# A change to a kernel

A Trainium2 kernel in Tile. Each change is traced through the code before it is run; then its result is given, and at the end why.

## The inputs

From the reference program:

~~~python
D_MODEL = 1024
BATCH = 1
SEQ = 256
DEPTH = 1
CTX_LEN = 256
GRID_W = 64
EPS = 1e-6
ATT_HEADS = 8
ATT_KV_HEADS = 2
ATT_GROUP = ATT_HEADS // ATT_KV_HEADS
HEAD_DIM = 128
ROPE_PAIRS_PER_AXIS = HEAD_DIM // 4
ROPE_THETA = 10000.0
Q_BLOCK = 128
GLA_HEADS = 4
GLA_DK = 64
GLA_DV = 128
GLA_RANK = 16
GLA_TAU = 16.0
GLA_CHUNK = 64
HY_WIDTH = 512
HY_ORDER = 2
HY_BANDS = 16
HY_EMB = 1 + 2 * HY_BANDS
HY_FFN = 64
HY_DECAY_SLOW = -math.log(1e-2) / 1.5
HY_DECAY_FAST = -math.log(1e-2) / 0.3
N_EXPERTS = 16
N_GROUPS = 4
EXPERTS_PER_GROUP = N_EXPERTS // N_GROUPS
TOP_K = 2
D_EXPERT = 512
N_BRANCH = 3
ATT_Q_W = ATT_HEADS * HEAD_DIM
ATT_KV_W = ATT_KV_HEADS * HEAD_DIM
GLA_K_W = GLA_HEADS * GLA_DK
GLA_V_W = GLA_HEADS * GLA_DV
KV_SPLITS = (ATT_KV_W, ATT_KV_W, GLA_K_W, GLA_V_W, 2 * GLA_RANK)
REST_SPLITS = (ATT_Q_W, GLA_K_W, GLA_V_W, 3 * HY_WIDTH, N_BRANCH * D_MODEL)
N_KV_COLS = sum(KV_SPLITS)
N_IN = N_KV_COLS + sum(REST_SPLITS)
DEPTH_2 = 2
PLE_DIM = 256
def setup_inputs(seed=0):
    out = dict(first_inputs(seed))
    for name, value in second_inputs(seed + 1).items():
        if name != "x":
            out[name + "_2"] = value
    return out
def setup_inputs(seed=0):
    import zlib
    import numpy as np
    out = dict(_drawn_inputs(seed))
    spreads = {}
    factors = {'q_norm_g': 8.0,
     'k_norm_g': 8.0,
     'gla_ba': 8.0,
     'gla_norm_g': 5.134,
     'hy_conv_b': 4.454,
     'hy_pos_b1': 8.0,
     'hy_sin_freq': 8.0,
     'hy_pos_b2': 5.719,
     'hy_decay': 2.85,
     'ab_q_norm_2': 8.0,
     'ab_kv_norm_2': 8.0,
     'c_subln_2': 8.0,
     'ffn_conv_b_2': 8.0}
    for name, (base, spread) in spreads.items():
        noise = np.random.default_rng([zlib.crc32(name.encode()), seed]).standard_normal(out[name].shape)
        drawn = base * np.exp(spread * noise) if base else spread * noise
        out[name] = jnp.asarray(drawn.astype(out[name].dtype))
    for name, factor in factors.items():
        out[name] = (out[name] * factor).astype(out[name].dtype)
    return out
~~~

## The kernel

This version passes the check below. Parts that the changes do not touch are left out, as marked.

~~~python
import math
from contextlib import ExitStack
import numpy as np
import concourse.bass as bass
import concourse.tile as tile
from concourse import mybir
F32 = mybir.dt.float32
F32R = mybir.dt.float32r
I32 = mybir.dt.int32
AF = mybir.ActivationFunctionType
OP = mybir.AluOpType
AX = mybir.AxisListType.X
PSUM = bass.MemoryType.PSUM
N = 256
D = 1024
CAP = 64
N_EXP = 16
ALPHA = 4 ** 0.25
LAMBDA_INIT = 0.8 - 0.6 * math.exp(-0.3)
FF = 2816
CGROUPS = {
    "base": "ident ones pick up ones16 slots prio invf_a invf_b",
# ... lines 23 to 29 left out
def shape_constants():
# ... lines 31 to 33 left out
    same = (s // 64) == (t // 64)
# ... lines 35 to 44 left out
    one["pick"] = np.tile(s % 32 == 0, (1, 128))
# ... lines 46 to 49 left out
    one["slots"] = np.tile(np.arange(64)[None, :] / 16, (128, 2))
    one["prio"] = np.tile((16 - np.arange(16))[None, :], (128, 1))
# ... lines 52 to 79 left out
    for nm, rot in (("invf_a", 16), ("invf_b", 32)):
        e = np.arange(0, rot, 2, dtype=f32) / f32(rot)
        one[nm] = np.tile((f32(1) / (f32(500000.0) ** e).astype(f32)).astype(f32)[None, :], (128, 1))
# ... lines 83 to 88 left out
    cols, groups, at, n = {}, {}, [], 0
# ... lines 90 to 99 left out
CCOLS, CSPAN, CDATA, CMASK = shape_constants()
def pack(w, kt, cols):
    k, m = w.shape
    v = w.reshape(k // (128 * kt), kt, 128, m // cols, cols)
    return np.ascontiguousarray(v.transpose(3, 0, 2, 1, 4)).reshape(-1, 128, kt * cols)
def feat(v):
    return np.ascontiguousarray(v.reshape(-1, 128).T)
def lay_out(I):
# ... lines 108 to 140 left out
    for i in range(2):
# ... lines 142 to 146 left out
        out[f"p{i}"] = np.ascontiguousarray(I["p_2"][i, 0].T)
    par = {
        "c": np.stack([feat(I["c"][0]), feat(I["c_ctx"])], 2).reshape(128, 16),
        "b_mod1": feat(I["b_mod"][0, :2048]),
        "norm1_g": feat(I["norm1_g"][0]),
        "conv_w": np.stack([feat(I["hy_conv_w"][0, j]) for j in range(3)], 1).reshape(128, 36),
        "conv_b": feat(I["hy_conv_b"][0]),
        "subln": feat(I["c_subln_2"][0]),
        "router_w": I["router_w"].reshape(8, 128, 16).transpose(1, 0, 2).reshape(128, 128),
    }
    for i in range(2):
        par[f"fconv_w{i}"] = np.stack([feat(I["ffn_conv_w_2"][i, j]) for j in range(3)], 1).reshape(128, 66)
        par[f"fconv_b{i}"] = feat(I["ffn_conv_b_2"][i])
        for k in ("ln_mix", "ln_ffn"):
            par[f"{k}_g{i}"] = feat(I[f"{k}_g_2"][i])
            par[f"{k}_b{i}"] = feat(I[f"{k}_b_2"][i])
    out["par"] = np.ascontiguousarray(np.concatenate([par[k] for k, _ in PAR], 1))
    out["pos_w1"], out["pos_w2"], out["pos_w3"] = I["hy_pos_w1"][0], I["hy_pos_w2"][0], I["hy_pos_w3"][0]
    out["pos_v"] = np.ascontiguousarray(np.stack([I["hy_pos_b1"][0], I["hy_pos_b2"][0], I["hy_sin_freq"][0]], 1))
    out["decay"] = I["hy_decay"].reshape(1, 2048)
    out["skip"] = I["hy_skip"].reshape(1, 1024)
    out["wa2"], out["ba"] = I["gla_wa2"][0].reshape(32, 256), I["gla_ba"].reshape(1, 512)
    out["b_mod2"] = I["b_mod"][:, 2048:]
    og = np.concatenate([np.arange(1, 128, 2), np.arange(0, 128, 2)])
    kg, qg = I["k_norm_g"][0], I["q_norm_g"][0]
    out["row_a"] = np.concatenate([kg[eo], kg[og], qg[eo], qg[og]])[None]
    out["gla_g"] = I["gla_norm_g"]
    out["row_b"] = np.concatenate([I["router_b"], I["ab_q_norm_2"][0], I["ab_kv_norm_2"][0]])[None]
    out["lam"] = I["c_lambda_2"].reshape(1, 256)
    out["norm2_g"] = I["norm2_g"]
    out["pos"] = I["positions_2"].reshape(2, 128).T
    for i in range(2):
        for k in ("ln_mix", "ln_ffn"):
            out[f"{k}_gb{i}"] = np.ascontiguousarray(np.concatenate([I[f"{k}_g_2"][i], I[f"{k}_b_2"][i]]))[None]
    return {k: np.ascontiguousarray(v) for k, v in out.items()}
PAR = [("c", 16), ("b_mod1", 16), ("norm1_g", 8), ("conv_w", 36), ("conv_b", 12), ("router_w", 128), ("subln", 1)]
for _i in range(2):
    PAR += [(f"fconv_w{_i}", 66), (f"fconv_b{_i}", 22)]
    for _k in ("ln_mix", "ln_ffn"):
        PAR += [(f"{_k}_g{_i}", 8), (f"{_k}_b{_i}", 8)]
ROW_A = [("kg", 128), ("kgs", 128), ("qg", 128), ("qgs", 128)]
ROW_B = [("router_b", 16), ("ab_q_g", 384), ("ab_kv_g", 256)]
def offsets(spec):
    out, n = {}, 0
    for k, w in spec:
        out[k] = slice(n, n + w)
        n += w
    return out, n
PCOLS, NPAR = offsets(PAR)
ROWS = {"row_a": offsets(ROW_A), "row_b": offsets(ROW_B)}
def stream_order():
    o = []
    def add(name, lo, hi, kt, cols, cut="k"):
        for i in range(lo, hi):
            o.append((name, i, kt, cols, cut))
    add("mod1", 0, 8, 1, 2048, None)
    add("w_kv", 0, 2, 4, 512)
    add("w_aq", 0, 4, 4, 512)
    add("w_gkq", 0, 2, 4, 512)
    add("w_gv", 0, 2, 4, 512)
    add("w_ga", 0, 1, 8, 32, "")
    m2 = 0
    for b in range(3):
        for j in range(4):
            add("w_brg", 4 * (2 - b) + j, 4 * (2 - b) + j + 1, 8, 256, "c")
            if b:
                add("mod2", m2, m2 + 1, 1, 2048, None)
                m2 += 1
            if b == 1 and j == 1:
                add("w_gog", 0, 2, 4, 512)
        if b == 0:
            add("w_br_att", 0, 4, 8, 256, "c")
            add("w_hyu", 0, 6, 8, 256, "c")
        else:
            for j in range(2):
                add("w_br_gla" if b == 1 else "w_br_hy", j, j + 1, 4, 512, "c")
                add("mod2", m2, m2 + 2, 1, 2048, None)
                m2 += 2
    add("w_out", 0, 4, 2, 1024, "c")
    for e in range(N_EXP + 1):
        if e < N_EXP:
            add("moe_gu", 4 * e, 4 * e + 4, 2, 1024, None)
        if e:
            add("moe_down", 2 * e - 2, 2 * e, 2, 1024, None)
    add("ab_c", 0, 4, 4, 336)
    add("ab_a", 0, 6, 4, 512)
    add("ab_q", 0, 2, 3, 384, "3")
    add("ab_kv", 0, 1, 2, 1024)
    add("ab_out", 0, 4, 2, 1024, "c")
    for i in range(2):
        if i:
            for n in range(4):
                add("c_qk", 2 * n, 2 * n + 2, 4, 512)
                add("c_v", n, n + 1, 8, 256)
            add("c_out", 0, 4, 2, 1024, "c")
        add(f"ple_proj{i}", 0, 1, 2, 1024)
        for j in range(11):
            add(f"ffn_gate{i}", j, j + 1, 8, 256, "c")
            add(f"ffn_up{i}", j, j + 1, 8, 256, "c")
            if j in range(1, 10):
                add(f"ffn_down{i}", j - 1, j, 2, 1024)
        add(f"ffn_down{i}", 9, 11, 2, 1024)
        add(f"ple_gate{i}", 0, 4, 4, 512)
    return o
BUFS = {"u8": 19, "u4": 8, "u2": 6, "u1": 3, "uh": 4, "us": 7}
RAW = {None: 3, "mod1": 8, "moe_gu": 9, "moe_down": 9}
PIECES = {"k": 2, "c": 2, "3": 3, "": 1}
AHEAD = {None: 3}
NEAR = 4
class Clocked:
    now = {"P": 0.0, "S": 0.0, "V": 0.0}
    there, last = {}, 0.0
    def __init__(self, engine, kind):
        self.engine, self.kind = engine, kind
    def __getattr__(self, name):
# ... lines 262 to 287 left out
    def __init__(self):
        self.jobs = []
    def add(self, gen):
        self.jobs.append([gen, max(Clocked.now["S"], Clocked.now["V"]) + 0.15])
        return gen
    def step(self):
        job = self.jobs[0]
        Clocked.last = 0.0
        if next(job[0], self) is self:
            self.jobs.pop(0)
        job[1] = Clocked.last + 0.15
    def tick(self):
        if self.jobs and Clocked.now["P"] >= self.jobs[0][1]:
            self.step()
    def finish(self, g):
        while any(j[0] is g for j in self.jobs):
            self.step()
def program(ctx, tc, A, out, dump=None):
# ... lines 306 to 308 left out
    sb = ctx.enter_context(tc.tile_pool(name="sb", bufs=1))
    pp = ctx.enter_context(tc.tile_pool(name="pp", bufs=8, space=PSUM))
    V, S, G, P = nc.vector, nc.scalar, nc.gpsimd, nc.tensor
    V, S, P = Clocked(V, "V"), Clocked(S, "S"), Clocked(P, "P")
# ... lines 313 to 315 left out
    def T(shape, name, dt=F32, tag=None):
        n = 4
        for s in shape[1:]:
            n *= s
        if tag is None:
            for t, lim in (("us", 128), ("uh", 512), ("u1", 1024), ("u2", 2048), ("u4", 4096), ("u8", 8192)):
                if n <= lim:
                    tag = t
                    break
        uid[0] += 1
        t = sb.tile(list(shape), dt, tag=tag, bufs=BUFS.get(tag, 1), name=f"{name}{uid[0]}")
        return t
    def T2(shape, name):
        n = 4 * math.prod(shape[1:])
        if n > 4096:
            return T(shape, name + "H", F32R), T(shape, name + "L", F32R)
        t = T([shape[0], 2, *shape[1:]], name, F32R)
        return t[:, 0], t[:, 1]
    def PS(name="ps"):
        uid[0] += 1
        t = pp.tile([128, 512], F32, tag="ps", bufs=8, name=f"{name}{uid[0]}")
        return t
    def mm3(ps, aH, aL, bH, bL, start, stop):
        P.matmul(ps, aH, bH, start=start, stop=False)
        P.matmul(ps, aH, bL, start=False, stop=False)
        P.matmul(ps, aL, bH, start=False, stop=stop)
    def split(h, l, src):
        S.activation(h, src, AF.Copy)
        V.tensor_tensor(l, src, h, op=OP.subtract)
    def bcast(ap, cols):
        return bass.AP(tensor=ap.tensor, offset=ap.offset, ap=[[0, 128], [1, cols]])
    def rsqrt(v, n, tag="us"):
        y = T([128, n], "rs", tag=tag)
        a = T([128, n], "rsa", tag=tag)
        V.tensor_scalar(y.bitcast(I32), v.bitcast(I32), -0.5, 1597463007.0, op0=OP.mult, op1=OP.add)
        for _ in range(3):
            V.tensor_tensor(a, y, y, op=OP.mult)
            V.scalar_tensor_tensor(a, a, -0.5, v, op0=OP.mult, op1=OP.mult)
            V.scalar_tensor_tensor(y, a, 1.5, y, op0=OP.add, op1=OP.mult)
        return y
    order = stream_order()
    pieces = [(i, u) for i, o in enumerate(order) for u in range(PIECES.get(o[4], 1))]
    raws, halves = {}, {}
    pos = {"raw": 0, "split": 0, "take": 0}
    def load(depth=None):
        at = order[pieces[min(pos["take"], len(pieces) - 1)][0]][0]
        while pos["raw"] < len(order) and len(raws) < (depth or RAW.get(at, RAW[None])):
            i = pos["raw"]
            name, b, kt, cols, _ = order[i]
            t = T([128, kt, cols], "raw", tag="u8")
            nc.sync.dma_start(t.rearrange("p k c -> p (k c)"), A[name][b])
            raws[i] = t
            pos["raw"] += 1
    def stream():
        load()
        here = pieces[pos["take"]][0]
        while pos["split"] < len(pieces) and len(halves) <= AHEAD.get(order[here][0], AHEAD[None]):
            i, u = pieces[pos["split"]]
            if i > here + NEAR:
# ... lines 375 to 391 left out
    def take(name, b, u=0):
        i, v = pieces[pos["take"]]
        assert order[i][:2] == (name, b) and u == v, (order[i], v, name, b, u)
        stream()
        pos["take"] += 1
        return halves.pop((i, u)) if order[i][4] is not None else raws.pop(i)
    side = Side()
    def lin_tok(name, first, nk, xs, mts, cols, evac, sub=None, cut=2, hold=0, ready=None):
        ps = {m: PS() for m in mts}
        at, n, kept = 0, nk * cut, []
        def go(m, w, at, last):
            c = sub.get(m, cols) if sub else cols
            kt = w[0].shape[1]
            for k in range(kt):
                h, l = xs(at + k, m)
                mm3(ps[m][:, :c], h, l, w[0][:, k, :c], w[1][:, k, :c], at + k == 0, last and k == kt - 1)
            if last:
                evac(m, ps[m])
            side.tick()
        for i in range(n):
            w = take(name, first + i // cut, i % cut)
            if i == 0 and ready:
                ready(mts[0])
            for m in mts[:1] if i < hold else mts:
                go(m, w, at, i == n - 1)
            if i < hold:
                kept.append((w, at))
            at += w[0].shape[1]
            if i == min(hold, n) - 1:
                for m in mts[1:]:
                    if ready:
                        ready(m)
                    for w, a in kept:
                        go(m, w, a, i == n - 1 and a == kept[-1][1])
                kept = []
    def lin_feat(wh, wl, j, x, ps):
        kt = wh.shape[1]
        c = slice(j * 128, j * 128 + 128)
        for k in range(kt):
            h, l = x(k)
            mm3(ps, wh[:, k, c], wl[:, k, c], h, l, k == 0, k == kt - 1)
    def feat_block(name, b, x, per=1):
        for u in range(2):
            wh, wl = take(name, b, u)
            for j in range(per):
                g = u * per + j
                if g % 2 == 0:
                    ps = PS()
                lin_feat(wh, wl, j, x, ps[:, (g % 2) * 256:(g % 2) * 256 + 256])
                side.tick()
                if g % 2:
                    yield ps
    cg = {}
    def load_consts(g, eng):
        sp = CSPAN[g]
        t = T([128, sp.stop - sp.start], "c_" + g, tag="c_base" if g == "base" else None)
        eng.dma_start(t, A["cdata"][:, sp])
        cg[g] = t
    def C(name):
        g, sl = CCOLS[name]
        return cg[g][:, sl]
    par = T([128, NPAR], "par", tag="par")
# ... lines 454 to 463 left out
    def load_row(name):
        cols, n = ROWS[name]
        t = T([128, n], name)
        S.dma_start(t, bcast(A[name], n))
        for k, c in cols.items():
            rows[k] = t[:, c]
    load_row("row_a")
    stream()
    ident = C("ident")
    def Pc(k):
        return par[:, PCOLS[k]]
    def Rc(k):
        return rows[k]
    st = {}
    def sin_of(dst, src, n, parts):
        k = T([parts, n], "sk")
        r = src
        magic = 12582912.0
        V.tensor_scalar(k, src, 1 / (2 * math.pi), magic, op0=OP.mult, op1=OP.add)
        V.tensor_scalar(k, k, magic, None, op0=OP.subtract)
        for part in turns():
            V.scalar_tensor_tensor(r, k, -part, r, op0=OP.mult, op1=OP.add)
        lim = 3.1415925
        V.tensor_scalar(r, r, lim, -lim, op0=OP.min, op1=OP.max)
        S.activation(dst, r, AF.Sin)
    def hy_filters():
# ... lines 490 to 552 left out
        E_, O_ = [], []
# ... lines 554 to 568 left out
        for w, src, base in ((0, E_, 0), (1, O_, 256)):
# ... lines 570 to 585 left out
    def mod_rows(w, k, ps):
        for j in range(4):
            P.matmul(ps[32 * j:32 * j + 32], cs[:, k], w[:, 0, j * 512:j * 512 + 512], start=k == 0, stop=k == 7)
    xnT = []
    for src in xc:
# ... lines 591 to 635 left out
    def xs_lat_ctx(k, m):
        h, l = hs[m // 2]
        c = slice((m % 2) * 128, (m % 2) * 128 + 128)
        return h[:, k, c], l[:, k, c]
    def by_k(pair):
        return lambda k: (pair[0][:, k], pair[1][:, k])
    def xs_of(pair):
        def f(k, m):
            c = slice(m * 128, m * 128 + 128)
            return pair[0][:, k, c], pair[1][:, k, c]
        return f
# ... lines 647 to 653 left out
    def attention():
        cos2, sin2 = (C(k).rearrange("p (m d) -> p m d", m=2) for k in ("cos2", "sin2"))
        tabs = {}
        for w in "kq":
# ... lines 658 to 660 left out
            tabs[w] = (a, b)
        def rms(src, nh):
            sq = T([128, nh, 128], "sq")
            V.tensor_tensor(sq, src, src, op=OP.mult)
            v = T([128, nh], "v")
            V.tensor_reduce(v, sq, axis=AX, op=OP.add)
            V.tensor_scalar(v, v, 1 / 128, 1e-6, op0=OP.mult, op1=OP.add)
            return rsqrt(v, nh)
        def rope(dst, src, w, m, nh):
            a, b = tabs[w]
            t = T([128, nh, 128], "rt")
            s4 = src.rearrange("p h (t d) -> p h t d", t=2)
            for h2 in range(2):
                V.tensor_tensor(t.rearrange("p h (t d) -> p h t d", t=2)[:, :, h2], s4[:, :, 1 - h2],
                                b[:, m, h2 * 64:h2 * 64 + 64].unsqueeze(1).to_broadcast([128, nh, 64]), op=OP.mult)
            V.tensor_tensor(dst, src, a[:, m].unsqueeze(1).to_broadcast([128, nh, 128]), op=OP.mult)
            V.tensor_tensor(dst, dst, t, op=OP.add)
# ... lines 678 to 715 left out
        def scores(h):
            qH, qL = qT[h // 2]
            for m in range(2):
                banks[h, m] = ps = PS()
                c = slice(m * 128, m * 128 + 128)
                mm3(ps, qH[:, h % 2, c], qL[:, h % 2, c], kTH[:, h // 4], kTL[:, h // 4], True, True)
        def soft(h):
            nb = []
            for m in range(2):
                nb.append(T([128, 1], "nb"))
                V.tensor_reduce(nb[m], banks[h, m], axis=AX, op=OP.max)
                V.tensor_scalar(nb[m], nb[m], rq[m][:, h:h + 1], -1.0, op0=OP.mult, op1=OP.mult)
            for m in range(2):
                e, sm = T([128, 512], "e"), T([128, 1], "sm")
                S.activation(e, banks.pop((h, m)), AF.Exp, bias=nb[m], scale=rq[m][:, h:h + 1], accum_out=sm)
                probs[h, m] = e, sm
        def norm(h):
            for m in range(2):
                e, sm = probs[h, m]
                V.reciprocal(sm, sm)
                V.tensor_scalar(e, e, sm, None, op0=OP.mult)
        def turn(h):
            pt = pts[h] = T([128, 4, 2, 128], "pT")
            for m in range(2):
                ps = PS()
                e, _ = probs.pop((h, m))
                for k in range(4):
                    P.transpose(ps[:, k * 128:k * 128 + 128], e[:, k * 128:k * 128 + 128], ident)
                S.activation(pt[:, :, m], ps.rearrange("p (k t) -> p k t", k=4), AF.Copy)
        def weigh(h):
            ps = PS()
            pt = pts.pop(h).rearrange("p k m t -> p k (m t)")
            g = slice(256 + (h // 4) * 128, 384 + (h // 4) * 128)
            for k in range(4):
                P.matmul(ps[:, :256], kv[:, k, g], pt[:, k], start=k == 0, stop=k == 3)
            if h % 2 == 0:
                pair = T2([128, 2, 256], "ya")
                ya.extend((pair[0][:, a], pair[1][:, a]) for a in range(2))
            split(*ya[h], ps[:, :256])
# ... lines 755 to 771 left out
    def ev_gkq(m, ps):
        if m < 2:
            S.activation(gkq[:, m], ps, AF.Copy)
        else:
            S.activation(cgk[:, m - 2], ps[:, :256], AF.Copy)
# ... lines 777 to 846 left out
        def add_o(h, rows, i, p, lhs, rhs, stop):
            P.matmul(po[h][rows, (2 * i + p) * 128:(2 * i + p) * 128 + 128], lhs, rhs, start=first[h], stop=stop)
            first[h] = False
# ... lines 850 to 945 left out
    def gate_cols():
        gog = T([128, 2, 512], "gog")
        lin_tok("w_gog", 0, 2, xs_of(hs[0]), range(2), 512, lambda m, ps: S.activation(gog[:, m], ps, AF.Copy))
        st["gog"] = gog
# ... lines 950 to 962 left out
    def hyena():
# ... lines 964 to 983 left out
        for o in range(2):
            YH, YL = T2([128, 4, 512], "Y")
# ... lines 986 to 1061 left out
    for b, br in ((2, "att"), (1, "gla"), (0, "hy")):
# ... lines 1063 to 1078 left out
        if br == "hy":
            mH, mL = T2([128, 8, 256], "m")
        per = 2 if br == "att" else 4
        for i in range(8 // per):
            for j, ps in enumerate(feat_block("w_br_" + br, i, ys, per // 2)):
                c = slice(per * i + 2 * j, per * i + 2 * j + 2)
                p2 = ps.rearrange("p (a t) -> p a t", a=2)
# ... lines 1086 to 1099 left out
    def lin_sq(name, xs, evac, before=()):
        ps = {(m, n): PS() for m in range(2) for n in range(2)}
        kept = []
        def go(m, n, q, w):
            for k in range(2):
                h, l = xs(2 * q + k, m)
                mm3(ps[m, n], h, l, w[0][:, k], w[1][:, k], q + k == 0, q + k == 4)
            side.tick()
        for q in range(4):
            if q in before:
                before[q]()
            for n in range(2):
                w = (n, q, take(name, q, n))
                go(0, *w)
                if q > 1:
                    kept.append(w)
                else:
                    go(1, *w)
        evac(0, [ps[0, n] for n in range(2)])
        for w in kept:
            go(1, *w)
        evac(1, [ps[1, n] for n in range(2)])
    load_row("row_b")
    g2n = T([128, D], "g2n")
    S.dma_start(g2n, bcast(A["norm2_g"], D))
    V.scalar_tensor_tensor(scale2, scale2, 1.0, g2n, op0=OP.add, op1=OP.mult)
    x1 = T([128, 2, D], "x1")
# ... lines 1127 to 1131 left out
    def ev_out(m, ps):
# ... lines 1133 to 1139 left out
        V.tensor_scalar(ss, ss, 1 / D, 1e-6, op0=OP.mult, op1=OP.add)
        r = rsqrt(ss, 1)
        h = T([128, D], "h2")
        V.scalar_tensor_tensor(h, x1[:, m], r, scale2, op0=OP.mult, op1=OP.mult)
        V.tensor_tensor(h, h, shift2, op=OP.add)
# ... lines 1145 to 1152 left out
        for k4 in range(2):
# ... lines 1154 to 1160 left out
    def R(shape, name):
        return T(shape, name, tag="us")
# ... lines 1163 to 1166 left out
    V.tensor_scalar(sc, sc, 0.5, 0.5, op0=OP.mult, op1=OP.add)
# ... lines 1168 to 1170 left out
    pr = T([128, 8, 6], "pair")
# ... lines 1172 to 1175 left out
    V.tensor_reduce(gs, pr, axis=AX, op=OP.max)
    def first_max(v, n, prio):
        shape = [128, 2, n]
        mx = R([128, 2], "fm")
        V.tensor_reduce(mx, v, axis=AX, op=OP.max)
        p = R(shape, "fp")
        V.tensor_tensor(p, v, mx.unsqueeze(2).to_broadcast(shape), op=OP.is_equal)
        V.tensor_tensor(p, p, prio.unsqueeze(1).to_broadcast(shape), op=OP.mult)
        V.tensor_reduce(mx, p, axis=AX, op=OP.max)
        V.tensor_tensor(p, p, mx.unsqueeze(2).to_broadcast(shape), op=OP.is_equal)
        return p
# ... lines 1187 to 1190 left out
    V.tensor_tensor(sel, sel, ing, op=OP.mult)
    V.tensor_scalar(ing, ing, big, -big, op0=OP.mult, op1=OP.add)
    V.tensor_tensor(sel, sel, ing, op=OP.add)
# ... lines 1194 to 1197 left out
    V.tensor_tensor(mask, oh1, oh2, op=OP.add)
    V.tensor_tensor(gates, mask, sc, op=OP.mult)
    den = R([128, 2], "den")
    V.tensor_reduce(den, gates, axis=AX, op=OP.add)
    V.reciprocal(den, den)
    V.tensor_tensor(gates, gates, den.unsqueeze(2).to_broadcast(E3), op=OP.mult)
# ... lines 1204 to 1226 left out
            def fetch(k, i):
                t = fw[turn[0] % 3]
                turn[0] += 1
                nc.sync.dma_start(t.rearrange("p k c -> p (k c)"), A["moe_" + k][i])
                return t
# ... lines 1232 to 1256 left out
    V.tensor_scalar(keep, most, float(CAP), None, op0=OP.is_le)
    V.tensor_scalar(gates, gates, keep, None, op0=OP.mult)
# ... lines 1259 to 1266 left out
    def gather(e):
# ... lines 1268 to 1270 left out
                V.tensor_scalar(dp[:, m, a].rearrange("p d s -> p (d s)"), C("slots"), rank[:, m, e + a:e + a + 1],
                                mask[:, m, e + a:e + a + 1], op0=OP.is_equal, op1=OP.mult)
# ... lines 1273 to 1296 left out
        for a in range(2):
            grouped[e + a] = (xg[:, :, a], back[:, a], gsl[:, a:a + 1])
    posi = T([128, 2], "posi", I32)
    S.dma_start(posi, A["pos"])
    posf = T([128, 2], "posf")
    V.tensor_copy(posf, posi)
    rot = {}
    for w, n in (("a", 8), ("b", 16)):
# ... lines 1305 to 1310 left out
        V.tensor_scalar(k, af, 1 / (2 * math.pi), magic, op0=OP.mult, op1=OP.add)
        V.tensor_scalar(k, k, magic, None, op0=OP.subtract)
        for part in turns():
            V.scalar_tensor_tensor(af, k, -part, af, op0=OP.mult, op1=OP.add)
        V.tensor_scalar(af, af, 3.1415925, -3.1415925, op0=OP.min, op1=OP.max)
        c2, s2 = T([128, 2, 2, n], "c2", tag="uh"), T([128, 2, 2, n], "s2", tag="uh")
        S.activation(s2[:, :, 1], ang, AF.Sin)
        V.tensor_scalar(s2[:, :, 0], s2[:, :, 1], -1.0, None, op0=OP.mult)
        S.activation(af, af, AF.Abs)
        V.tensor_scalar(af, af, -1.0, math.pi / 2, op0=OP.mult, op1=OP.add)
        S.activation(c2[:, :, 0], ang, AF.Sin)
        V.tensor_copy(c2[:, :, 1], c2[:, :, 0])
        rot[w] = (c2, s2)
    gated, hids, done = {}, {}, {}
    low, high = slice(0, 64), slice(64, 128)
    def gate_up(e, i, ps):
        w = take("moe_gu", 4 * e + i)
        for k in range(2):
            x = grouped[e][0][:, 2 * i + k]
            for a, q in enumerate((low, high)):
                P.matmul(ps[q], x, w[:, k, a * 512:a * 512 + 512], start=i + k == 0, stop=i + k == 4)
        if i == 3:
            t = T([128, 512], "gu")
            S.activation(t, ps, AF.Copy)
            gated[e] = t
    def hidden(e):
        t = gated.pop(e)
        ps = PS()
        for f in range(4):
            P.transpose(ps[:, f * 128:f * 128 + 128], t[:, f * 128:f * 128 + 128], ident)
        p4 = ps.rearrange("p (f w s) -> p f w s", f=4, w=2)
        hid = T([128, 4, 64], "hid")
        S.activation(hid, p4[:, :, 0], AF.Silu)
        V.tensor_tensor(hid, hid, p4[:, :, 1], op=OP.mult)
        hids[e] = hid
    def down(e):
        hid = hids.pop(e)
        _, back, gsl = grouped.pop(e)
        ps = PS()
        for i in range(2):
            w = take("moe_down", 2 * e + i)
            for k in range(2):
                for a, q in enumerate((low, high)):
                    P.matmul(ps[q], hid[:, 2 * i + k], w[:, k, a * 512:a * 512 + 512], start=i + k == 0, stop=i + k == 2)
        yH, yL = T2([128, 512], "y")
        y = T([128, 512], "y")
        V.scalar_tensor_tensor(y, ps, gsl, g2, op0=OP.mult, op1=OP.mult)
        split(yH, yL, y)
        done[e] = (yH, yL, back)
    def combine(e):
        yH, yL, back = done.pop(e)
        for m in range(2):
            for w, y in enumerate((yH, yL)):
                for n, q in enumerate((low, high)):
                    P.matmul(pa[m][n], back[q, m * 128:m * 128 + 128], y[q], start=False, stop=e == N_EXP - 1 and w == 1)
    side.finish(side.add(gather(0)))
    for e in range(N_EXP + 1):
        if e < N_EXP:
            if e % 2 == 0 and e + 2 < N_EXP:
                nxt = side.add(gather(e + 2))
            ps = PS()
            for i in range(4):
                gate_up(e, i, ps)
                if i == 0 and e > 1:
                    combine(e - 2)
                if i == 1 and e:
                    hidden(e - 1)
                if i > 1:
                    side.tick()
            if e % 2 and e + 1 < N_EXP:
                side.finish(nxt)
        else:
            combine(e - 2)
            hidden(e - 1)
        if e:
            down(e - 1)
    combine(N_EXP - 1)
    x = T([128, 2, D], "x2")
    def sum_x(m):
        for n in range(2):
            c = slice(n * 512, n * 512 + 512)
            if n:
                V.tensor_copy(x[:, m, c], pa[m][n])
            else:
                S.activation(x[:, m, c], pa[m][n], AF.Copy)
    def feat_tile(hl, src, m, nk, affine=None):
        c = slice(m * 128, m * 128 + 128)
        for k4 in range(0, nk, 4):
            w = min(4, nk - k4)
            ps = PS()
            for a in range(w):
                P.transpose(ps[:, a * 128:a * 128 + 128], src[:, m, (k4 + a) * 128:(k4 + a) * 128 + 128], ident)
            v = ps[:, :w * 128].rearrange("p (a t) -> p a t", a=w)
            if affine:
                t = T([128, 4, 128], "aff")
                for a in range(w):
                    k = k4 + a
                    S.activation(t[:, a], v[:, a], AF.Identity, scale=affine[0][:, k:k + 1], bias=affine[1][:, k:k + 1])
                v = t[:, :w]
            split(hl[0][:, k4:k4 + w, c], hl[1][:, k4:k4 + w, c], v)
    def to_feat(src, nk):
        hl = T2([128, nk, 256], "x")
        for m in range(2):
            feat_tile(hl, src, m, nk)
        return hl
    def rope2(v, w, m, nh):
        c2, s2 = rot[w]
        n = c2.shape[3]
        t = T([128, nh, 2, n], "rp", tag="u1")
        v4 = v.rearrange("p h (t n) -> p h t n", t=2)
        for a in range(2):
            V.tensor_tensor(t[:, :, a], v4[:, :, 1 - a], s2[:, m, a].unsqueeze(1).to_broadcast([128, nh, n]), op=OP.mult)
        V.tensor_tensor(v, v, c2[:, m].rearrange("p t n -> p (t n)").unsqueeze(1).to_broadcast([128, nh, 2 * n]), op=OP.mult)
        V.tensor_tensor(v4, v4, t, op=OP.add)
    def soft(ps, scale, e, nb, sm, add=None):
        p2 = ps.rearrange("p (m t) -> p m t", m=2)
        if add is not None:
            V.scalar_tensor_tensor(e, p2, scale, add, op0=OP.mult, op1=OP.add)
            p2, scale = e, 1.0
        V.tensor_reduce(nb, p2, axis=AX, op=OP.max)
        V.tensor_scalar(nb, nb, -scale, None, op0=OP.mult)
        for m in range(2):
            S.activation(e[:, m], p2[:, m], AF.Exp, bias=nb[:, m:m + 1], scale=scale, accum_out=sm[:, m:m + 1])
    def diagonal(r):
        n = r.shape[1]
        d = T([128, n, 128], "diag", tag="u1")
        V.reciprocal(r, r)
        for m in range(n):
            V.tensor_scalar(d[:, m], ident, r[:, m:m + 1], None, op0=OP.mult)
        return d
    def score_pair(get, p):
        banks = [PS(), PS()]
        for m in range(2):
            c = slice(m * 128, m * 128 + 128)
            for a in range(2):
                qh, ql, kh, kl = get(2 * p + a)
                mm3(banks[a][:, m * 256:m * 256 + 256], qh[:, c], ql[:, c], kh, kl, True, True)
        return banks
    def turn_head(e, d=None):
        t = T([128, 2, 256], "pp", tag="u4")
        ps = PS()
        for m in range(2):
            for k in range(2):
                o, i = ps[:, (k * 2 + m) * 128:(k * 2 + m) * 128 + 128], e[:, m, k * 128:k * 128 + 128]
                if d is None:
                    P.transpose(o, i, ident)
                else:
                    P.matmul(o, i, d[:, m], start=True, stop=True)
        S.activation(t, ps.rearrange("p (k t) -> p k t", k=2), AF.Copy)
        return t
    def pair_attention(get, scale, add, v, y, base):
        probs, pts = {}, {}
        yH, yL = y
        def weigh(p):
            ps = PS()
            for k in range(2):
                for a in range(2):
                    c = slice(p * 128 + a * 64, p * 128 + a * 64 + 64)
                    P.matmul(ps[a * 64:a * 64 + 64, :256], v[:, k, c], pts[2 * p + a][:, k], start=k == 0, stop=k == 1)
            split(yH[:, base + p], yL[:, base + p], ps[:, :256])
# ... lines 1471 to 1488 left out
    def load_p(i):
        pt = T([128, 2, 256], "pt")
        S.dma_start(pt, A[f"p{i}"].rearrange("(k p) t -> p k t", p=128))
        hl = T2([128, 2, 256], "p")
        split(*hl, pt)
        return hl
    def ple_proj(i, p):
        o = T([128, 2, D], "pq")
        ws = [take(f"ple_proj{i}", 0, k) for k in range(2)]
        for m in range(2):
            for n in range(2):
                ps = PS("pq")
                for k in range(2):
                    h, l = xs_of(p)(k, m)
                    c = slice(n * 512, n * 512 + 512)
                    mm3(ps, h, l, ws[k][0][:, 0, c], ws[k][1][:, 0, c], k == 0, k == 1)
                S.activation(o[:, m, n * 512:n * 512 + 512], ps, AF.Copy)
        return o
    def mixer_ab(x, evac):
        load_consts("win", S)
        p = load_p(0)
        lnc = C("lnc").rearrange("p (m t) -> p m t", m=2)
        xf = T2([128, 8, 256], "x")
        xs = xs_of(xf)
        def ready(m):
            sum_x(m)
            feat_tile(xf, x, m, 8)
# ... lines 1516 to 1532 left out
        def ev_qk(n, m, ps):
            S.activation(qk[n][:, m], ps, AF.Copy)
            rope2(qk[n][:, m].rearrange("p (h d) -> p h d", h=8)[:, :, :16], "a", m, 8)
# ... lines 1536 to 1545 left out
        def get_a(h):
            q = slice((h % 2) * 64, (h % 2) * 64 + 64)
            return qT[0][q, h // 2], qT[1][q, h // 2], kT[0][q, h // 2], kT[1][q, h // 2]
# ... lines 1549 to 1571 left out
        for t in (qb.rearrange("p m (h d) -> p m h d", h=8), kb):
# ... lines 1573 to 1581 left out
            bT += [h_, l_]
        jb = side.add(pair_attention(lambda h: [t[:, h] for t in bT], 96 ** -0.5, None, vb.rearrange("p m h d -> p m (h d)"), y, 4))
        side.tick()
        side.finish(ja)
        st["p"] = p
        lin_sq("ab_out", xs_of(y), evac, {2: lambda: side.finish(jb)})
        dump("abH", y[0])
    def mixer_c(x, evac):
        xf = T2([128, 8, 256], "x")
        xs = xs_of(xf)
        lam, sg = (lambda t: (t[:, 0:1], t[:, 1:2]))(T([128, 2], "lam"))
        pr = T([128, 2, 64], "lamp")
        lp = T([128, 256], "lamv")
        S.dma_start(lp, bcast(A["lam"], 256))
        lp = lp.rearrange("p (a b d) -> p a b d", a=2, b=2)
        V.tensor_tensor(pr, lp[:, :, 0], lp[:, :, 1], op=OP.mult)
        l2 = T([128, 2], "lam2")
        V.tensor_reduce(l2, pr, axis=AX, op=OP.add)
        S.activation(l2, l2, AF.Exp)
        V.scalar_tensor_tensor(lam, l2[:, 1:2], -LAMBDA_INIT, l2[:, 0:1], op0=OP.add, op1=OP.subtract)
        V.tensor_scalar(sg, Pc("subln"), 1.0 - LAMBDA_INIT, None, op0=OP.mult)
        yH, yL = T2([128, 8, 256], "yc")
        def attention(n, qk, vc):
            def get(j):
                h, q = j // 2, slice((j % 2) * 64, (j % 2) * 64 + 64)
                return qk[0][q, h], qk[1][q, h], qk[0][q, 2 + h], qk[1][q, 2 + h]
            nb, sm = (lambda t: (t[:, 0], t[:, 1]))(T([128, 2, 2, 2, 2], "sm"))
            banks = [ps for h in range(2) for ps in score_pair(get, h)]
            es = [T([128, 2, 2, 256], "pe") for _ in range(2)]
            for j, ps in enumerate(banks):
                a, h = j % 2, j // 2
                soft(ps, 0.125, es[h][:, a], nb[:, a, h], sm[:, a, h])
            yield
            V.reciprocal(sm[:, 1], sm[:, 1])
            V.scalar_tensor_tensor(sm[:, 1], sm[:, 1], lam, sm[:, 0], op0=OP.mult, op1=OP.mult)
            for h, e in enumerate(es):
                for m in range(2):
                    V.scalar_tensor_tensor(e[:, 0, m], e[:, 1, m], sm[:, 1, h, m:m + 1], e[:, 0, m], op0=OP.mult, op1=OP.add)
            sq = T([128, 2, 2], "s2")
            V.scalar_tensor_tensor(sq, sm[:, 0], 1e-5, sm[:, 0], op0=OP.mult, op1=OP.mult)
            yield
            pts = [turn_head(e[:, 0]) for e in es]
            yield
            ps = PS("oc")
            for h, pt in enumerate(pts):
                for m in range(2):
                    c = slice((2 * m + h) * 128, (2 * m + h) * 128 + 128)
                    for k in range(2):
                        P.matmul(ps[:, c], pt[:, k, m * 128:m * 128 + 128], vc[:, k, h * 128:h * 128 + 128], start=k == 0, stop=k == 1)
            o, o2 = (T([128, 4, 128], w) for w in ("oc", "oc2"))
            S.activation(o.rearrange("p h d -> p (h d)"), ps, AF.Copy)
            S.activation(o2.rearrange("p h d -> p (h d)"), ps, AF.Square)
            v = T([128, 4], "cv")
            V.tensor_reduce(v, o2, axis=AX, op=OP.add)
            v2 = v.rearrange("p (m h) -> p m h", m=2)
            V.scalar_tensor_tensor(v2, v2, 1 / 128, sq.rearrange("p h m -> p m h"), op0=OP.mult, op1=OP.add)
            r = rsqrt(v, 4)
            V.tensor_tensor(o, o, r.unsqueeze(2).to_broadcast([128, 4, 128]), op=OP.mult)
            yield
            ps = PS()
            for h in range(2):
                for m in range(2):
                    P.transpose(ps[:, h * 256 + m * 128:h * 256 + m * 128 + 128], o[:, 2 * m + h], ident)
            k, p2 = slice(2 * n, 2 * n + 2), ps.rearrange("p (a t) -> p a t", a=2)
            S.activation(yH[:, k], p2, AF.Copy, scale=sg)
            V.scalar_tensor_tensor(yL[:, k], p2, sg, yH[:, k], op0=OP.mult, op1=OP.subtract)
        jobs = []
        def ready(m):
            feat_tile(xf, x, m, 8)
        for n in range(4):
            qk, vc = T([128, 2, 512], "qk"), T([128, 2, 256], "vc")
            lin_tok("c_qk", 2 * n, 2, xs, range(2), 512, lambda m, ps: S.activation(qk[:, m], ps, AF.Copy),
                    hold=0 if n else 4, ready=None if n else ready)
            for m in range(2):
                rope2(qk[:, m].rearrange("p (h d) -> p h d", d=64)[:, :, :16], "a", m, 8)
            lin_tok("c_v", n, 1, xs, range(2), 256, lambda m, ps: S.activation(vc[:, m], ps[:, :256], AF.Copy))
            if n == 3:
                st["p"] = load_p(1)
            if n > 1:
                side.finish(jobs[n - 2])
            jobs.append(side.add(attention(n, to_feat(qk, 4), vc)))
        lin_sq("c_out", xs_of((yH, yL)), evac, {q: lambda q=q: side.finish(jobs[q]) for q in range(4)})
        dump("ycH", yH)
    def norm_rows(v, m):
        bs = T([128, 2, 6], "bs")
        for n in range(2):
            V.bn_stats(bs[:, n], v[:, m, n * 512:n * 512 + 512])
        mv = T([128, 2], "mv")
        V.bn_aggr(mv, bs)
        w = T([128, 1], "var")
        V.tensor_scalar(w, mv[:, 1:2], 1e-5, None, op0=OP.add)
        r = rsqrt(w, 1)
        V.tensor_scalar(v[:, m], v[:, m], mv[:, 0:1], r, op0=OP.subtract, op1=OP.mult)
    def layer(x, kind, i, run):
        v = T([128, 2, D], "v")
        def evac(m, ps):
            for n in range(2):
                c = slice(n * 512, n * 512 + 512)
                V.scalar_tensor_tensor(v[:, m, c], x[:, m, c], ALPHA, ps[n], op0=OP.mult, op1=OP.add)
            norm_rows(v, m)
        run(evac)
        gb = T([128, 2, D], "gb")
        S.dma_start(gb.rearrange("p a d -> p (a d)"), bcast(A[f"{kind}_gb{i}"], 2 * D))
        f = T2([128, 8, 256], "x")
        def feats(m):
            feat_tile(f, v, m, 8, (Pc(f"{kind}_g{i}"), Pc(f"{kind}_b{i}")))
        def rest(m):
            V.tensor_tensor(v[:, m], v[:, m], gb[:, 0], op=OP.mult)
            V.tensor_tensor(v[:, m], v[:, m], gb[:, 1], op=OP.add)
        return v, f, feats, rest
    def ffn(i, xf, evac):
        pd = [[PS("pd") for _ in range(2)] for _ in range(2)]
        fw = Pc(f"fconv_w{i}").rearrange("p (j c) -> p j c", j=3)
        fb = Pc(f"fconv_b{i}")
        hid, ws = {}, {}
        def down(j, m, k):
            hH, hL = hid[j]
            if (j, k) not in ws:
                ws[j, k] = take(f"ffn_down{i}", j, k)
            wh, wl = ws[j, k]
            c = slice(m * 128, m * 128 + 128)
            for n in range(2):
                v = slice(n * 512, n * 512 + 512)
                mm3(pd[m][n], hH[:, k, c], hL[:, k, c], wh[:, 0, v], wl[:, 0, v], j == 0 and k == 0, j == 10 and k == 1)
            if m:
                ws.pop((j, k))
        for j in range(11):
            pq = [ps for w in ("gate", "up") for ps in feat_block(f"ffn_{w}{i}", j, by_k(xf))]
            c = T([128, 2, 256], "fc")
            for a in range(2):
                u, d, q = pq[0][:, a * 256:a * 256 + 256], c[:, a], 2 * j + a
                S.activation(d, u, AF.Identity, bias=fb[:, q:q + 1], scale=fw[:, 1, q:q + 1])
                V.scalar_tensor_tensor(d[:, 1:], u[:, :255], fw[:, 0, q:q + 1], d[:, 1:], op0=OP.mult, op1=OP.add)
                V.scalar_tensor_tensor(d[:, :255], u[:, 1:], fw[:, 2, q:q + 1], d[:, :255], op0=OP.mult, op1=OP.add)
            S.activation(c, c, AF.Gelu_apprx_tanh)
            V.tensor_tensor(c, c, pq[1].rearrange("p (a t) -> p a t", a=2), op=OP.mult)
            hid[j] = T2([128, 2, 256], "fh")
            split(*hid[j], c)
            if 0 < j < 10:
                for k in range(2):
                    for m in range(2):
                        down(j - 1, m, k)
        for j, m, k in ((9, 0, 0), (9, 0, 1), (9, 1, 0), (10, 0, 0), (10, 0, 1), (9, 1, 1), (10, 1, 0), (10, 1, 1)):
            down(j, m, k)
            if (j, k) == (10, 1):
                evac(m, pd[m])
    for i in range(2):
        x, xf, feats, rest = layer(x, "ln_mix", i, lambda evac: (mixer_c if i else mixer_ab)(x, evac))
        feats(0)
        pq = ple_proj(i, st.pop("p"))
        feats(1)
        for m in range(2):
            rest(m)
        dump(f"xa{i}", x)
        x, xf, feats, rest = layer(x, "ln_ffn", i, lambda evac: ffn(i, xf, evac))
        def ready(m):
            feats(m)
            rest(m)
        def evac(m, n, ps):
            c = slice(n * 512, n * 512 + 512)
            s = T([128, 512], "sig")
            S.activation(s, ps, AF.Sigmoid)
            V.tensor_tensor(s, s, pq[:, m, c], op=OP.mult)
            V.tensor_tensor(x[:, m, c], x[:, m, c], s, op=OP.add)
            if i == 1:
                nc.sync.dma_start(out[0, m * 128:m * 128 + 128, c], x[:, m, c])
        for n in range(2):
            lin_tok(f"ple_gate{i}", 2 * n, 2, xs_of(xf), range(2), 512, lambda m, ps: evac(m, n, ps),
                    hold=0 if n else 4, ready=None if n else ready)
        dump(f"xp{i}", x)
def turns():
    c1 = 6.28125
    c2 = float((np.float32(2 * math.pi - c1).view(np.uint32) & np.uint32(0xFFFFF000)).view(np.float32))
    return c1, c2, 2 * math.pi - c1 - c2
def build(nc, arrays, dump_outs=None):
    A = {k: nc.dram_tensor("in_" + k, a.shape, mybir.dt.from_np(a.dtype), kind="ExternalInput").ap() for k, a in arrays.items()}
    out = nc.dram_tensor("out_0_dram", (1, N, D), F32, kind="ExternalOutput").ap()
    with tile.TileContext(nc) as tc, ExitStack() as ctx:
        program(ctx, tc, A, out, dump_outs(nc) if dump_outs else None)
def kernel(**inputs):
    import concourse.bacc as bacc
    from concourse.bass_utils import run_bass_kernel_spmd
    arrays = lay_out({k: np.asarray(v) for k, v in inputs.items()})
    nc = bacc.Bacc("TRN2", target_bir_lowering=False, num_devices=1)
    build(nc, arrays)
    r = run_bass_kernel_spmd(nc, [{"in_" + k: v for k, v in arrays.items()}], core_ids=[0])
    return r.results[0]["out_0_dram"]
~~~

## The check

Each version is built for the chip and then run in the instruction-level simulator with its race detector on. The run must end, and the outputs must be finite and agree with the reference within bounds. A version can fail by a data race, a semaphore race, a deadlock, NaN or inf, wrong values, a read of memory that it has not written, or a refusal by the build. The simulator fills memory that was never written with NaN and refuses most reads of bytes that still belong to an earlier tile. Tile gives a tile its slot at its first write; tiles of one tag take their slots in the order in which the code first writes them, while other ready work may be reordered; a deadlock over slots is found when the kernel is built.

## Change 1, to the kernel above

~~~diff
--- before.py
+++ after.py
@@ -157,9 +157,6 @@
     for i in range(2):
         par[f"fconv_w{i}"] = np.stack([feat(I["ffn_conv_w_2"][i, j]) for j in range(3)], 1).reshape(128, 66)
         par[f"fconv_b{i}"] = feat(I["ffn_conv_b_2"][i])
-        for k in ("ln_mix", "ln_ffn"):
-            par[f"{k}_g{i}"] = feat(I[f"{k}_g_2"][i])
-            par[f"{k}_b{i}"] = feat(I[f"{k}_b_2"][i])
     out["par"] = np.ascontiguousarray(np.concatenate([par[k] for k, _ in PAR], 1))
     out["pos_w1"], out["pos_w2"], out["pos_w3"] = I["hy_pos_w1"][0], I["hy_pos_w2"][0], I["hy_pos_w3"][0]
     out["pos_v"] = np.ascontiguousarray(np.stack([I["hy_pos_b1"][0], I["hy_pos_b2"][0], I["hy_sin_freq"][0]], 1))
@@ -182,8 +179,6 @@
 PAR = [("c", 16), ("b_mod1", 16), ("norm1_g", 8), ("conv_w", 36), ("conv_b", 12), ("router_w", 128), ("subln", 1)]
 for _i in range(2):
     PAR += [(f"fconv_w{_i}", 66), (f"fconv_b{_i}", 22)]
-    for _k in ("ln_mix", "ln_ffn"):
-        PAR += [(f"{_k}_g{_i}", 8), (f"{_k}_b{_i}", 8)]
 ROW_A = [("kg", 128), ("kgs", 128), ("qg", 128), ("qgs", 128)]
 ROW_B = [("router_b", 16), ("ab_q_g", 384), ("ab_kv_g", 256)]
 def offsets(spec):
@@ -351,6 +346,14 @@
         for _ in range(3):
             V.tensor_tensor(a, y, y, op=OP.mult)
             V.scalar_tensor_tensor(a, a, -0.5, v, op0=OP.mult, op1=OP.mult)
+            V.scalar_tensor_tensor(y, a, 1.5, y, op0=OP.add, op1=OP.mult)
+        return y
+    def rsqrt1(v, eps):
+        w, y, a = (T([128, 1], "rs") for _ in range(3))
+        V.tensor_scalar(w, v, eps, -0.5, op0=OP.add, op1=OP.mult)
+        V.tensor_scalar(y.bitcast(I32), w.bitcast(I32), -0.5, 519526879.0, op0=OP.mult, op1=OP.add)
+        for _ in range(3):
+            V.tensor_scalar(a, y, y, w, op0=OP.mult, op1=OP.mult)
             V.scalar_tensor_tensor(y, a, 1.5, y, op0=OP.add, op1=OP.mult)
         return y
     order = stream_order()
@@ -1321,6 +1324,17 @@
         S.activation(c2[:, :, 0], ang, AF.Sin)
         V.tensor_copy(c2[:, :, 1], c2[:, :, 0])
         rot[w] = (c2, s2)
+    lam, sg = (lambda t: (t[:, 0:1], t[:, 1:2]))(T([128, 2], "lam"))
+    pr = T([128, 2, 64], "lamp")
+    lp = T([128, 256], "lamv")
+    S.dma_start(lp, bcast(A["lam"], 256))
+    lp = lp.rearrange("p (a b d) -> p a b d", a=2, b=2)
+    V.tensor_tensor(pr, lp[:, :, 0], lp[:, :, 1], op=OP.mult)
+    l2 = T([128, 2], "lam2")
+    V.tensor_reduce(l2, pr, axis=AX, op=OP.add)
+    S.activation(l2, l2, AF.Exp)
+    V.scalar_tensor_tensor(lam, l2[:, 1:2], -LAMBDA_INIT, l2[:, 0:1], op0=OP.add, op1=OP.subtract)
+    V.tensor_scalar(sg, Pc("subln"), 1.0 - LAMBDA_INIT, None, op0=OP.mult)
     gated, hids, done = {}, {}, {}
     low, high = slice(0, 64), slice(64, 128)
     def gate_up(e, i, ps):
@@ -1393,7 +1407,7 @@
                 V.tensor_copy(x[:, m, c], pa[m][n])
             else:
                 S.activation(x[:, m, c], pa[m][n], AF.Copy)
-    def feat_tile(hl, src, m, nk, affine=None):
+    def feat_tile(hl, src, m, nk):
         c = slice(m * 128, m * 128 + 128)
         for k4 in range(0, nk, 4):
             w = min(4, nk - k4)
@@ -1401,12 +1415,6 @@
             for a in range(w):
                 P.transpose(ps[:, a * 128:a * 128 + 128], src[:, m, (k4 + a) * 128:(k4 + a) * 128 + 128], ident)
             v = ps[:, :w * 128].rearrange("p (a t) -> p a t", a=w)
-            if affine:
-                t = T([128, 4, 128], "aff")
-                for a in range(w):
-                    k = k4 + a
-                    S.activation(t[:, a], v[:, a], AF.Identity, scale=affine[0][:, k:k + 1], bias=affine[1][:, k:k + 1])
-                v = t[:, :w]
             split(hl[0][:, k4:k4 + w, c], hl[1][:, k4:k4 + w, c], v)
     def to_feat(src, nk):
         hl = T2([128, nk, 256], "x")
@@ -1589,17 +1597,6 @@
     def mixer_c(x, evac):
         xf = T2([128, 8, 256], "x")
         xs = xs_of(xf)
-        lam, sg = (lambda t: (t[:, 0:1], t[:, 1:2]))(T([128, 2], "lam"))
-        pr = T([128, 2, 64], "lamp")
-        lp = T([128, 256], "lamv")
-        S.dma_start(lp, bcast(A["lam"], 256))
-        lp = lp.rearrange("p (a b d) -> p a b d", a=2, b=2)
-        V.tensor_tensor(pr, lp[:, :, 0], lp[:, :, 1], op=OP.mult)
-        l2 = T([128, 2], "lam2")
-        V.tensor_reduce(l2, pr, axis=AX, op=OP.add)
-        S.activation(l2, l2, AF.Exp)
-        V.scalar_tensor_tensor(lam, l2[:, 1:2], -LAMBDA_INIT, l2[:, 0:1], op0=OP.add, op1=OP.subtract)
-        V.tensor_scalar(sg, Pc("subln"), 1.0 - LAMBDA_INIT, None, op0=OP.mult)
         yH, yL = T2([128, 8, 256], "yc")
         def attention(n, qk, vc):
             def get(j):
@@ -1662,33 +1659,26 @@
             jobs.append(side.add(attention(n, to_feat(qk, 4), vc)))
         lin_sq("c_out", xs_of((yH, yL)), evac, {q: lambda q=q: side.finish(jobs[q]) for q in range(4)})
         dump("ycH", yH)
-    def norm_rows(v, m):
-        bs = T([128, 2, 6], "bs")
-        for n in range(2):
-            V.bn_stats(bs[:, n], v[:, m, n * 512:n * 512 + 512])
-        mv = T([128, 2], "mv")
-        V.bn_aggr(mv, bs)
-        w = T([128, 1], "var")
-        V.tensor_scalar(w, mv[:, 1:2], 1e-5, None, op0=OP.add)
-        r = rsqrt(w, 1)
-        V.tensor_scalar(v[:, m], v[:, m], mv[:, 0:1], r, op0=OP.subtract, op1=OP.mult)
     def layer(x, kind, i, run):
         v = T([128, 2, D], "v")
+        gb = T([128, 2, D], "gb")
+        halves = (slice(0, 512), slice(512, 1024))
         def evac(m, ps):
-            for n in range(2):
-                c = slice(n * 512, n * 512 + 512)
+            if m == 0:
+                S.dma_start(gb.rearrange("p a d -> p (a d)"), bcast(A[f"{kind}_gb{i}"], 2 * D))
+            bs = T([128, 2, 6], "bs")
+            for n, c in enumerate(halves):
                 V.scalar_tensor_tensor(v[:, m, c], x[:, m, c], ALPHA, ps[n], op0=OP.mult, op1=OP.add)
-            norm_rows(v, m)
+                V.bn_stats(bs[:, n], v[:, m, c])
+            mv = T([128, 2], "mv")
+            V.bn_aggr(mv, bs)
+            r = rsqrt1(mv[:, 1:2], 1e-5)
+            for c in halves:
+                V.scalar_tensor_tensor(v[:, m, c], v[:, m, c], mv[:, 0:1], gb[:, 0, c], op0=OP.subtract, op1=OP.mult)
+                V.scalar_tensor_tensor(v[:, m, c], v[:, m, c], r, gb[:, 1, c], op0=OP.mult, op1=OP.add)
         run(evac)
-        gb = T([128, 2, D], "gb")
-        S.dma_start(gb.rearrange("p a d -> p (a d)"), bcast(A[f"{kind}_gb{i}"], 2 * D))
         f = T2([128, 8, 256], "x")
-        def feats(m):
-            feat_tile(f, v, m, 8, (Pc(f"{kind}_g{i}"), Pc(f"{kind}_b{i}")))
-        def rest(m):
-            V.tensor_tensor(v[:, m], v[:, m], gb[:, 0], op=OP.mult)
-            V.tensor_tensor(v[:, m], v[:, m], gb[:, 1], op=OP.add)
-        return v, f, feats, rest
+        return v, f, lambda m: feat_tile(f, v, m, 8)
     def ffn(i, xf, evac):
         pd = [[PS("pd") for _ in range(2)] for _ in range(2)]
         fw = Pc(f"fconv_w{i}").rearrange("p (j c) -> p j c", j=3)
@@ -1726,17 +1716,12 @@
             if (j, k) == (10, 1):
                 evac(m, pd[m])
     for i in range(2):
-        x, xf, feats, rest = layer(x, "ln_mix", i, lambda evac: (mixer_c if i else mixer_ab)(x, evac))
+        x, xf, feats = layer(x, "ln_mix", i, lambda evac: (mixer_c if i else mixer_ab)(x, evac))
         feats(0)
         pq = ple_proj(i, st.pop("p"))
         feats(1)
-        for m in range(2):
-            rest(m)
         dump(f"xa{i}", x)
-        x, xf, feats, rest = layer(x, "ln_ffn", i, lambda evac: ffn(i, xf, evac))
-        def ready(m):
-            feats(m)
-            rest(m)
+        x, xf, feats = layer(x, "ln_ffn", i, lambda evac: ffn(i, xf, evac))
         def evac(m, n, ps):
             c = slice(n * 512, n * 512 + 512)
             s = T([128, 512], "sig")
@@ -1747,7 +1732,7 @@
                 nc.sync.dma_start(out[0, m * 128:m * 128 + 128, c], x[:, m, c])
         for n in range(2):
             lin_tok(f"ple_gate{i}", 2 * n, 2, xs_of(xf), range(2), 512, lambda m, ps: evac(m, n, ps),
-                    hold=0 if n else 4, ready=None if n else ready)
+                    hold=0 if n else 4, ready=None if n else feats)
         dump(f"xp{i}", x)
 def turns():
     c1 = 6.28125
~~~

### Trace

1. Hunks in order.
- `lay_out` and `PAR`: drop the `ln_*_g/b` columns, so `par` shrinks by 64 columns and `PCOLS` is recomputed.
- New `rsqrt1`: three `[128, 1]` tiles of tag `us`, a new seed constant, pointer scalars `y`, `w`.
- The `lam`/`sg` block moves to before the MoE loop: `lam` and `l2` (`us`), `pr` (`uh`), `lp` (`u1`).
- `feat_tile` loses `affine` and the `aff` tile (`u2`).
- `mixer_c` loses the `lam` block.
- `norm_rows` folds into `evac`. `gb` (`u8`) is loaded at `m == 0` and the affine is applied to `v`.
- Main loop: `rest` and `ready` are removed, and `ready=feats`.

2. `PAR`. Do the keys still match? `lay_out` concatenates `par[k] for k, _ in PAR`, and both sides lose the same eight keys. The only printed readers, ``Pc(f"{kind}_g{i}")`` and its `_b` twin, are deleted. `subln` precedes the removed columns and `Pc` reads by name. This is consistent.

3. The seed of `rsqrt1`. `w = (v + eps) * -0.5`. With u = v + eps, halving lowers the bit pattern by 2^23 and the sign bit is set, so the signed int32 reading is bits(u) − 2^23 − 2^31.
- Times −0.5: −bits(u)/2 + 2^22 + 2^30 = −bits(u)/2 + 4194304 + 1073741824.
- The wanted seed is 1597463007 − bits(u)/2, so the constant must be 1597463007 − 1077936128 = 519526879, which equals the printed `519526879.0`.
- The Trainium skill's page on DVE perf modes says compute is fp32 and integers convert exactly only below 2^24. The error is about 128 units in the pattern, or 1e-5 relative, against a seed error of about 3 %.
- For u = 1: bits 1065353216, seed 1064786399, about 0.966. This is positive and inside int32.

4. The iteration. `V.tensor_scalar(a, y, y, w, mult, mult)` gives a = y·y·w = −0.5·u·y², and then y = (a + 1.5)·y, which is the Newton step. From 0.966: a = −0.4667, y = 0.9983, then 0.999996, then 1.0. Both pointer scalars are fp32 SBUF `[128, 1]` tiles starting at partition 0, so they share a dtype and a quadrant. `w` and `y` are written before their first reads and `a` before its read. The arithmetic holds.

5. The affine. The first instruction gives (v − mean)·g and the second gives that·r + b, which equals (v − mean)·r·g + b. `gb[:, 0]` is g and `gb[:, 1]` is b, by ``np.concatenate([I[f"{k}_g_2"][i], I[f"{k}_b_2"][i]])``. The DMA at `m == 0` must precede all reads. `lin_sq` calls `evac(0, …)` and then `evac(1, …)`. `ffn` reaches `(10, 0, 1)` before `(10, 1, 1)`. `feats` now transposes the finished `v`, so `split` reads PSUM directly, as its non-affine path for `to_feat` does, with one PSUM input per VectorE instruction. `bn_stats(bs[:, n], v[:, m, c])` follows the write of the same half on VectorE through a tracked tile. The values are unchanged.

6. The local name `halves` in `layer` shadows the dict `halves` of `program`. It is assigned inside `layer`, so it is local there. `take` and `stream` close over the dict of `program`, so there is no clash.

7. The moved `lam` block. The name `pr` is rebound at program level. Its earlier printed reader, `V.tensor_reduce(gs, pr, …)`, comes before the rebinding. `lam` and `sg` are read in `attention` of `mixer_c` by closure, and each is written in the block. `LAMBDA_INIT` and `Pc("subln")` exist already. The temporaries `pr`, `lp` and `l2` die after one or two reads. One `uh` slot of 4 is needed while `rot` holds `c2`, `s2`. For n = 8 and n = 16 that is 2 × 2 = 4 tiles with `tag="uh"`, and `BUFS["uh"]` is 4.

8. Is a `uh` slot free for `pr`? Its size is 4·2·64 = 512 bytes. In `T`, 512 > 128 and 512 <= 512, so the tag is `uh`.
- The loop `for w, n in (("a", 8), ("b", 16))` writes `s2` and `c2` on both trips and stores them in `rot[w]`.
- After trip "a", 2 slots are held, and after trip "b", 4 slots are held.
- `pr` is first written right after the loop, as the fifth live tile of a four-slot tag. It needs one of the four to be released.
- Release follows the last access. `rot["a"]` is read by `rope2(…, "a", m, 8)` in `ev_qk` and in `mixer_c`, far later. `rot["b"]` is read through `rope2` inside `mixer_ab`. Its calls lie in omitted lines and are not printed. Both trips' tiles are stored for `rope2`, and every printed call of it comes after the MoE loop.

9. Why does the passing code fit? In `mixer_c` of layer 1, `mixer_ab` is finished, so only `rot["a"]` is live. That leaves 2 `uh` slots free for `lamp`. The constant 4 equals the four rotation tables, and this agrees with the count. `rope2` and `diagonal` force `tag="u1"`, and the printed tiles between the rot loop and the end of `mixer_ab` are not of 129 to 512 bytes (`hid` is 1024, `bs` is 48). The omitted `gather` and `mixer_ab` lines cannot be counted.

10. Does waiting for a slot close a cycle, or can `pr` simply be deferred? `pr` waits until the last "b" rope in `mixer_ab`. First writes within a tag keep code order.
- `l2` (8 bytes, `us`) is first written by `V.tensor_reduce(l2, pr, …)`, so it depends on `pr`.
- Every later `us` tile is first written after `l2`.
- The later `us` tiles must include one needed before the "b" rope. `mixer_ab` loads `ab_q_g` and `ab_kv_g` for norms ahead of the `ab_q` and `ab_kv` projections. Those lines are omitted, but the only printed inverse root, `rsqrt`, allocates `tag="us"`.
- `gather(e + 2)` is also issued after `l2`, and it supplies a new `gsl` per pair, with its tile omitted.
- The chain is: the "b" rope needs those `us` writes, those wait on `l2`, `l2` waits on `pr`, and `pr` waits on the release of a table after that rope.
- `lp` adds to it. It is a `u1` tile (1024 bytes) held until `pr` is written, so 3 slots drop to 2 across the MoE loop, where `hid` and `rp` live.
- The cycle does not depend on timing.

11. Remaining pressure. `lam` now holds one of 7 `us` slots from the MoE loop to layer 1. In `evac` the peak is `bs`, `mv`, `w`, `y`, `a` with `bs` dead after `bn_aggr`, one fewer than before by count (`var`, `rs`, `rsa` were also three), so in fact equal, plus `lam`. This is tight but unproven. `gb` now takes a `u8` slot at `evac(0)` while `lin_sq` keeps weights. The total against 19 cannot be formed because `stream` is partly omitted. Both points lead to the same kind of failure if they bite. `BUFS` is unchanged, so space does not grow, and no PSUM tile is added.

12. Weighing. The arithmetic of `rsqrt1` and the affine closes cleanly, and no race or unwritten read appears. The fifth `uh` tile, `pr`, meets four live rotation tables, and its dependant `l2` blocks the `us` order before those tables can be released. The last link rests partly on omitted lines. The `us`, `u1` and `u8` pressure ranks below it as possible only. The forecast is a slot deadlock, reported when the kernel is built.

Verdict before the run: it deadlocks (chance of passing: 12 in 100).

### Result

The version deadlocked.

~~~text
DeadlockException: Deadlock detected!
Tile lamp687_5542 (needed by I-5545, InstTensorTensor from kernel.py::280) is waiting for a slot of tag 'uh' of pool 'sb' (bufs=4); all of that tag's slots are held by c2680_5515, c2684_5533, s2681_5516, s2685_5534.
Tile raw721_5730 (needed by I-5731, InstDMACopy from kernel.py::369) is waiting for a slot of tag 'u8' of pool 'sb' (bufs=19); all of that tag's slots are held by h2H604_3929, h2L605_3930, raw611_3936, raw614_3968, raw617_4000, raw628_4096, raw629_4098, raw630_4100, raw631_4102, raw632_4104, raw633_4106, raw699_5612, raw700_5618, raw702_5629, raw707_5657, raw708_5663, raw711_5677, raw713_5701, raw720_5724.
If the tiles on a line above must be live at the same time, raise bufs= for their tag or give some of them another tag.
  line 1751, in kernel: build(nc, arrays)
  line 1744, in build: with tile.TileContext(nc) as tc, ExitStack() as ctx:
~~~

## Trying a fix

Steps 8 to 10 found it: `lamp687` is the `pr` of the moved block, and the four `uh` slots are held by the rotation tables `c2680`, `s2681`, `c2684`, `s2685`. The `raw721` line for `u8` is likely the weight stream backed up behind that stop. The product needs no tile of its own, so it can overwrite half of `lp`; `lam` leaves `us`, where step 11 counts it as new pressure.

~~~diff
--- before.py
+++ after.py
@@ -1325,12 +1325,11 @@
         V.tensor_copy(c2[:, :, 1], c2[:, :, 0])
         rot[w] = (c2, s2)
-    lam, sg = (lambda t: (t[:, 0:1], t[:, 1:2]))(T([128, 2], "lam"))
-    pr = T([128, 2, 64], "lamp")
+    lam, sg = (lambda t: (t[:, 0:1], t[:, 1:2]))(T([128, 2], "lam", tag="lam_sg"))
     lp = T([128, 256], "lamv")
     S.dma_start(lp, bcast(A["lam"], 256))
     lp = lp.rearrange("p (a b d) -> p a b d", a=2, b=2)
-    V.tensor_tensor(pr, lp[:, :, 0], lp[:, :, 1], op=OP.mult)
+    V.tensor_tensor(lp[:, :, 0], lp[:, :, 0], lp[:, :, 1], op=OP.mult)
     l2 = T([128, 2], "lam2")
-    V.tensor_reduce(l2, pr, axis=AX, op=OP.add)
+    V.tensor_reduce(l2, lp[:, :, 0], axis=AX, op=OP.add)
     S.activation(l2, l2, AF.Exp)
     V.scalar_tensor_tensor(lam, l2[:, 1:2], -LAMBDA_INIT, l2[:, 0:1], op0=OP.add, op1=OP.subtract)
~~~

With no `lamp` tile, `uh` again holds only the four tables, and `l2` waits for nothing but its `us` slot and `lp`. The in-place product names the same elements in input and output. The tag `lam_sg` defaults to one buffer of 8 bytes before padding, against 256 bytes freed in `par`. What remains is a hidden `u8` shortage from the earlier `gb`, or `lp` in `u1`; both look less likely than a pass. Chance of passing: 82 in 100.

The patched version passed the check.

The run confirms that the build orders all instructions and that the values hold once no `lamp` tile asks for `uh`; the patched version was not run on a chip. The patch cures the fault for the check. It keeps every part of the change and spends one small buffer of its own tag on `lam`. The in-place product and the tag `lam_sg` ran together, so neither is proven alone, and the need for the tag is unproven.

## Why change 1 failed

The rule is Tile's: a tile needs a free slot of its tag at its first write, and a slot returns only after its holder's last access. A wait for a slot is harmless unless the holders' last accesses depend on work ordered behind the waiting tile. In the passing kernel the same line stood in `mixer_c`, likely after the last read of `rot["b"]`, so two slots were free.

On a chip. The build stops while the instructions are being ordered, so no program exists and nothing reaches a chip.

The trace in hindsight. Step 8 decided it. The main findings hold, but four side clauses are false. Step 10 places `rp` in the MoE loop, while `rope2` makes it only after that loop. Step 10 says that `mixer_ab` loads `ab_q_g` and `ab_kv_g`, while `load_row("row_b")` loads both before the MoE loop and outside `mixer_ab`. Step 10 also calls `rsqrt` the only printed inverse root, while the change adds `rsqrt1`, whose tiles are also `us`. Step 11's "one fewer than before" is wrong, and its own correction to equal is right. Steps 8 to 10 rested on left-out lines for the read of `rot["b"]` and for the `us` tile that closes the cycle; the message confirms the holders, not that link. Step 11's `us` doubt is not settled by the patched version, which gives `lam` a tag of its own. Its `u8` doubt is settled: the patched version keeps the load of `gb` in `evac` at `m == 0` and passed.

To carry over. If the tag is full, check whether the holders' last reads depend on work ordered behind the new tile.
